# A change to a kernel

A Trainium2 kernel in Tile for eight cores. Each change is traced through the code before it is run; then its result is given, and at the end why.

## The inputs

From the reference program:

~~~python
D_MODEL = 1024
BATCH = 1
SEQ = 512
DEPTH = 1
HEAD_DIM = 64
N_ATT_HEADS = 6
N_KV_GROUPS = 2
ATT_WIDTH = N_ATT_HEADS * HEAD_DIM
KV_WIDTH = N_KV_GROUPS * HEAD_DIM
N_IDX_HEADS = 8
IDX_DIM = 32
TOPK_MAX = 256
Q_BLOCK = 128
CONV_CHANNELS = 384
SHORT_CONV_K = 3
N_CROSS_HEADS = 4
CROSS_WIDTH = N_CROSS_HEADS * HEAD_DIM
MEM_LEN = 256
N_BRANCHES = 3
D_FF = 2816
FFN_CONV_K = 3
ROPE_THETA = 500000.0
ROPE_FRACTION = 4
NORM_EPS = 1e-6
PROJ_SIZES = (ATT_WIDTH, KV_WIDTH, KV_WIDTH, N_IDX_HEADS * IDX_DIM, IDX_DIM, N_IDX_HEADS,
              3 * CONV_CHANNELS, CROSS_WIDTH, N_BRANCHES * D_MODEL)
PROJ_WIDTH = sum(PROJ_SIZES)
kernel_name = "hybrid_dsa_shortconv_memxattn_convffn"
_drawn_inputs = setup_float32
def setup_float32(seed: int = 0) -> dict:
    key = jax.random.key(0)
    ks = jax.random.split(key, 20)
    def w(k, shape, fan_in):
        return jax.random.normal(k, shape, jnp.float32) * fan_in ** -0.5
    def gain(k, shape):
        return 1.0 + 0.02 * jax.random.normal(k, shape, jnp.float32)
    return {
        "x": jax.random.normal(ks[0], (BATCH, SEQ, D_MODEL), jnp.float32),
        "mem": jax.random.normal(ks[1], (BATCH, MEM_LEN, D_MODEL), jnp.float32),
        "g_mix": gain(ks[2], (DEPTH, D_MODEL)),
        "w_in": w(ks[3], (DEPTH, D_MODEL, PROJ_WIDTH), D_MODEL),
        "b_gate": 0.02 * jax.random.normal(ks[4], (DEPTH, N_BRANCHES * D_MODEL), jnp.float32),
        "conv_w_short": w(ks[5], (DEPTH, SHORT_CONV_K, CONV_CHANNELS), SHORT_CONV_K),
        "w_att_out": w(ks[6], (DEPTH, ATT_WIDTH, D_MODEL), ATT_WIDTH),
        "w_conv_out": w(ks[7], (DEPTH, CONV_CHANNELS, D_MODEL), CONV_CHANNELS),
        "w_mem_out": w(ks[8], (DEPTH, CROSS_WIDTH, D_MODEL), CROSS_WIDTH),
        "w_o": w(ks[9], (DEPTH, D_MODEL, D_MODEL), D_MODEL),
        "g_mem": gain(ks[10], (DEPTH, D_MODEL)),
        "w_mem_kv": w(ks[11], (DEPTH, D_MODEL, 2 * CROSS_WIDTH), D_MODEL),
        "g_ffn": gain(ks[12], (DEPTH, D_MODEL)),
        "w_up": w(ks[13], (DEPTH, D_MODEL, 2 * D_FF), D_MODEL),
        "conv_w_ffn": w(ks[14], (DEPTH, FFN_CONV_K, 2 * D_FF), FFN_CONV_K),
        "w_down": w(ks[15], (DEPTH, D_FF, D_MODEL), D_FF),
        "g_final": gain(ks[16], (D_MODEL,)),
    }
def setup_float32(seed=0):
    import zlib
    import numpy as np
    out = dict(_drawn_inputs(seed))
    spreads = {}
    factors = {'b_gate': 8.0, 'g_mem': 8.0, 'g_ffn': 4.328, 'g_final': 2.864}
    for name, (base, spread) in spreads.items():
        noise = np.random.default_rng([zlib.crc32(name.encode()), seed]).standard_normal(out[name].shape)
        drawn = base * np.exp(spread * noise) if base else spread * noise
        out[name] = __import__('jax').numpy.asarray(drawn.astype(out[name].dtype))
    for name, factor in factors.items():
        out[name] = (out[name] * factor).astype(out[name].dtype)
    return out
def setup_inputs():
    return {k: jnp.asarray(v).astype(jnp.bfloat16) for k, v in setup_float32(0).items()}
~~~

## The kernel

This version passes the check below. Parts that the changes do not touch are left out, as marked.

~~~python
import ml_dtypes
import numpy as np
import concourse.bass as bass
from concourse import mybir
from concourse.mybir import ActivationFunctionType as F
from concourse.mybir import AluOpType as A
AX = mybir.AxisListType.X
BF = mybir.dt.bfloat16
F32 = mybir.dt.float32
EPS = 1e-6
BIG = 1e30
T8 = 8
ROUNDS = 5
TOPK = 128
THETA = 500000.0
def input_shard_spec():
    ax = ("core_a", "core_b", "hbm")
    return {
        "w_down": (None, ax, None),
        "mem": (None, ax, None),
    }
def _tables():
    p = np.arange(128)
    ident = np.eye(128, dtype=np.float32)
    j16 = (p[:, None] % 16 == p[None, :] % 16).astype(np.float32)
    cb = np.concatenate([ident, -ident * BIG, j16], axis=1)
    pair = (p[:, None] % 32 == p[None, :] % 32).astype(np.float32)
    mtq = np.zeros((128, 16), np.float32)
# ... lines 29 to 40 left out
    mask = np.zeros((8, 128, 128), np.float32)
    rope = np.zeros((8, 64, 48), np.float32)
    fa = (np.float32(THETA) ** (-np.arange(8, dtype=np.float32) / np.float32(8))).astype(np.float32)
    fi = (np.float32(THETA) ** (-np.arange(4, dtype=np.float32) / np.float32(4))).astype(np.float32)
    for c in range(8):
# ... lines 46 to 50 left out
        ai = (pos[:, None] * fi[None, :]).astype(np.float32).astype(np.float64)
        rope[c] = np.concatenate(
            [np.cos(aa), np.cos(aa), -np.sin(aa), np.sin(aa),
             np.cos(ai), np.cos(ai), -np.sin(ai), np.sin(ai)], 1)
    return cb.astype(ml_dtypes.bfloat16), cf, mask.astype(ml_dtypes.bfloat16), rope
def kernel(tc, ins, outs):
    nc = tc.nc
    G = [list(range(8))]
# ... lines 59 to 61 left out
    mask_d = nc.inline_tensor(maskv, name="mask_d")
    rope_d = nc.inline_tensor(ropev, name="rope_d")
    NCF = cfv.shape[1]
    pid = nc.sync.partition_id()
    V, S, P, PE = nc.vector, nc.scalar, nc.gpsimd, nc.tensor
    w_in = ins["w_in"][0]
    NOSYNC = mybir.DependencyInfo(mybir.DependencyClass.NoSync, mybir.DependencyReason.DATA)
    SYNC = mybir.DependencyInfo(mybir.DependencyClass.Sync, mybir.DependencyReason.DATA)
    with tc.sbuf_pool(name="sb", bufs=1) as sb, tc.psum_pool(name="ps", bufs=1) as ps:
        def T(name, shape, dt=BF, tag=None, bufs=1):
            if tag is None:
                return sb.tile(shape, dt, name=name)
            return sb.tile(shape, dt, name=name, tag=tag, bufs=bufs)
        def T5(name, shape):
            return T(name, shape, F32, tag="f512", bufs=5)
        def PS(name, tag, shape=(128, 512), dt=F32):
            bufs = {"S": 3, "a": 2, "g": 2, "t": 1}[tag]
            return ps.tile(list(shape), dt, name=name, tag=tag, bufs=bufs)
        kiT_src, kiT_all = T("kiT_src", [32, 64]), T("kiT_all", [32, 8, 64])
        hsrc, hT_all = T("hsrc", [128, 512]), T("hT_all", [128, 8, 512])
        qkT, kT_all = T("qkT", [128, 4, 4, 16]), T("kT_all", [128, 8, 64])
        kT_src = T("kT_src", [128, 64])
        vq_bf, v_all = T("vq_bf", [128, 384]), T("v_all", [128, 4, 128])
        kmT_src, kmT_all = T("kmT_src", [128, 64]), T("kmT_all", [128, 8, 64])
        vm_src, vm_all = T("vm_src", [32, 256]), T("vm_all", [128, 2, 256])
# ... lines 87 to 89 left out
        h2_all = [T(f"h2_all{i}", [128, 8, 256]) for i in range(2)]
        d_src = [None, None]
        d_all = [T(f"d_all{i}", [128, 8, 256]) for i in range(2)]
        o_src = [T(f"o_src{i}", [128, 256]) for i in range(2)]
        o_all = [T(f"o_all{i}", [128, 2, 4, 256]) for i in range(2)]
        big = []
        def ld(out, in_, lag=3):
            i = nc.sync.dma_start(out=out, in_=in_)
            if len(big) >= lag:
                tc.add_manual_dep(i.ins, big[-lag].ins.name, SYNC, reason="bounded loads in flight")
            big.append(i)
        cb = T("cb", [128, 384])
        S.dma_start(out=cb[:, 0:128], in_=cb_d[:, 0:128])
        w_idx = T("w_idx", [128, 8, 296], tag="wi")
        def ld_idx(eng, h):
            eng.dma_start(out=w_idx[:, 2 * h:2 * h + 2, :],
                          in_=w_in[256 * h:256 * h + 256, 640:936].rearrange("(k p) n -> p k n", p=128))
        ld_idx(S, 0)
        S.preload_act_table(F.Exp)
        vec = T("vec", [32, 128])
        vec2 = T("vec2", [32, 128])
        zt = T("zt", [128, 512])
        V.memset(zt[:], 0.0)
        V.memset(vec[:], 0.0)
        V.memset(vec2[:], 0.0)
        zrow = zt[0:1, :]
        x2 = T("x2", [128, 1024])
        xv = ins["x"][0].rearrange("(b c i) d -> c b i d", b=4, c=8, i=16)
        gmr = T("gmr", [8, 128])
        nc.sync.dma_start(out=gmr[:], in_=ins["g_mix"][0].rearrange("(k p) -> k p", p=128))
        nc.sync.dma_start(out=x2[0:64, :], in_=xv[bass.ds(pid, 1)])
        for h in range(1, 4):
            ld_idx(nc.sync, h)
        rope = T("rope", [64, 48], F32)
        nc.sync.dma_start(out=rope[:], in_=rope_d[bass.ds(pid, 1)])
        cf = T("cf", [128, NCF], F32)
        nc.sync.dma_start(out=cf[:], in_=cf_d[:, :])
        nc.sync.dma_start(out=cb[:, 128:384], in_=cb_d[:, 128:384])
        w_qkv = T("w_qkv", [128, 8, 640])
        for h in range(4):
            ld(w_qkv[:, 2 * h:2 * h + 2, :],
               w_in[256 * h:256 * h + 256, 0:640].rearrange("(k p) n -> p k n", p=128))
        mask = T("mask", [128, 128])
        nc.sync.dma_start(out=mask[:], in_=mask_d[bass.ds(pid, 1)])
        memr = T("memr", [32, 1024])
        nc.sync.dma_start(out=memr[:], in_=ins["mem"][0])
        nc.sync.dma_start(out=vec[8:16, :], in_=ins["g_mem"][0].rearrange("(k p) -> k p", p=128))
        nc.sync.dma_start(out=vec[16:19, :],
                          in_=ins["b_gate"][0].rearrange("(c j p) -> c j p", c=8, p=128)[bass.ds(pid, 1)])
        nc.sync.dma_start(out=vec[19:22, 0:48],
                          in_=ins["conv_w_short"][0].rearrange("t (c p) -> c t p", c=8)[bass.ds(pid, 1)])
        w_g = T("w_g", [128, 8, 384])
        gw = w_in[:, 2344:5416].rearrange("(k p) (c n) -> c p k n", p=128, c=8)
        for h in range(2):
            ld(w_g[:, 4 * h:4 * h + 4, :], gw[bass.ds(pid, 1), :, 4 * h:4 * h + 4, :])
        w_c = T("w_c", [128, 8, 3, 48])
        for k in (1, 2, 0):
            ld(w_c[:, :, k, :], w_in[:, 936 + 384 * k:936 + 384 * k + 384]
               .rearrange("(k p) (c n) -> c p k n", p=128, c=8)[bass.ds(pid, 1)])
        w_mkv = T("w_mkv", [128, 8, 512], tag="wm")
        def ld_mkv(half):
            for h in range(2):
                ld(w_mkv[:, 4 * h:4 * h + 4, 256 * half:256 * half + 256],
                   ins["w_mem_kv"][0][512 * h:512 * h + 512, 256 * half:256 * half + 256]
                   .rearrange("(k p) n -> p k n", p=128))
        ld_mkv(0)
        w_qc = T("w_qc", [128, 8, 256], tag="wqc")
        for h in range(2):
# ... lines 158 to 171 left out
        for h in range(8):
            ld(w_o[:, h, :], ins["w_o"][0][128 * h:128 * h + 128, :], lag=3)
        nc.sync.dma_start(out=vec2[0:8, :], in_=ins["g_ffn"][0].rearrange("(k p) -> k p", p=128))
        for gv in range(2):
            cw = ins["conv_w_ffn"][0][:, gv * 2816:(gv + 1) * 2816].rearrange("t (c n) -> c t n", c=8)
            r0 = 8 + gv * 9
            for j, m in enumerate((128, 128, 96)):
                nc.sync.dma_start(out=vec2[r0 + 3 * j:r0 + 3 * j + 3, 0:m], in_=cw[bass.ds(pid, 1), :, 128 * j:128 * j + m])
        w_up = T("w_up", [128, 8, 2, 352])
        for gv in range(2):
            uv = ins["w_up"][0][:, gv * 2816:(gv + 1) * 2816].rearrange("(k p) (c n) -> c p k n", p=128, c=8)
            for h in range(4):
                ld(w_up[:, 2 * h:2 * h + 2, gv, :], uv[bass.ds(pid, 1), :, 2 * h:2 * h + 2, :], lag=4)
        w_up_last = big[-1]
        w_d = T("w_d", [128, 3, 1024], tag="wm")
        late = []
        for j_, m_ in enumerate((128, 128, 96)):
            late.append(nc.sync.dma_start(out=w_d[0:m_, j_, :], in_=ins["w_down"][0][128 * j_:128 * j_ + m_, :]))
        gfin = T("gfin", [128, 256])
        for q in range(4):
            gl = nc.sync.dma_start(out=gfin[32 * q:32 * q + 32, :],
                              in_=ins["g_final"][256 * q:256 * q + 256].partition_broadcast(32))
            late.append(gl)
        ident, nident = cb[:, 0:128], cb[:, 128:256]
        j16b = cb[:, 256:384]
        j16f, pair, mtq, btg = cf[:, 0:128], cf[:, 128:256], cf[:, 256:272], cf[:, 272:276]
        NT = ROUNDS + 1
# ... lines 199 to 204 left out
        ) as cc:
            sems = list(cc.sems)
            def send(dst, src, **kw):
                s = sems.pop(0)
                n = cc.remote_dma_broadcast_einops(dst, src, remote_sem=s, **kw)
                return s, n, dst
            def recv(h):
                cc.wait_inc(h[0], h[1], acquire=[h[2]])
            order = tc.manual_schedule(engines={mybir.EngineType.PE})
            order.__enter__()
            def warm(n, tag="S"):
                dm = PS("dm", tag)
                for _ in range(n):
                    PE.matmul(dm[:], lhsT=zt[:, 0:128], rhs=zt[:], start=True, stop=True)
            warm(5)
            vps = PS("vps", "t", (128, 64), BF)
            PE.transpose(vps[:, 0:8], gmr[:], ident[0:8, 0:8])
            gmix = T("gmix", [128, 8], F32)
            V.tensor_copy(gmix[:], vps[:, 0:8])
            warm(2)
            nhalf = T("nhalf", [128, 1], F32)
            V.memset(nhalf[:], -0.5)
            def rstd_of(name, mean, p0, p1, eps=True, link=lambda e, i: None):
                r = T(name, [128, 1], F32)
                if eps:
                    ms = T(name + "_ms", [128, 1], F32)
                    link("V", V.tensor_scalar(out=ms[p0:p1], in0=mean, scalar1=EPS, scalar2=None, op0=A.add))
                    mean = ms[p0:p1]
                P.tensor_tensor(out=r[p0:p1], in0=mean, in1=nhalf[p0:p1], op=A.pow)
                return r
            def mean_eps(name, ss_):
                pp = PS(name, "t", (128, 4))
                PE.matmul(pp[:, 0:1], lhsT=pair, rhs=ss_, start=True, stop=True)
                return pp[:, 0:1]
            junk = T("junk", [128, 1024])
            ss = T("ss", [128, 1], F32)
            S.activation(out=junk[0:64], in_=x2[0:64, :], func=F.Square, scale=1.0 / 32, accum_out=ss[0:64])
            rstd = rstd_of("rstd", ss[0:64], 0, 64)
            xps = PS("xps", "a", (128, 8, 64), BF)
            for k in range(8):
                PE.transpose(xps[:, k, :], x2[0:64, k * 128:(k + 1) * 128], ident[0:64, 0:64])
            warm(1)
            xg = T("xg", [128, 8, 64])
            for h in range(2):
                V.tensor_tensor(out=xg[:, 4 * h:4 * h + 4], in0=xps[:, 4 * h:4 * h + 4],
                                in1=gmix[:, 4 * h:4 * h + 4].unsqueeze(2).to_broadcast([128, 4, 64]), op=A.mult)
            pi = PS("pi", "a")
            for k in range(8):
                PE.matmul(pi[0:64, 0:296], lhsT=xg[:, k, :], rhs=w_idx[:, k, :], start=k == 0, stop=k == 7)
            rt = T("rt", [64, 48], F32)
            V.tensor_scalar(out=rt[:], in0=rope[:], scalar1=rstd[0:64, :], scalar2=None, op0=A.mult)
            def do_rope(name, src, nh, half, c, s_, outs_, behind=lambda i: None):
                a = T(name + "_a", [64, nh, 2 * half], F32)
                b = T(name + "_b", [64, nh, 2 * half], F32)
                behind(V.tensor_tensor(out=a[:], in0=src[:, :, 0:2 * half],
                                in1=c.unsqueeze(1).to_broadcast([64, nh, 2 * half]), op=A.mult))
                behind(V.tensor_tensor(out=b[:, :, 0:half], in0=src[:, :, half:2 * half],
                                in1=s_[:, 0:half].unsqueeze(1).to_broadcast([64, nh, half]), op=A.mult))
                behind(V.tensor_tensor(out=b[:, :, half:2 * half], in0=src[:, :, 0:half],
                                in1=s_[:, half:2 * half].unsqueeze(1).to_broadcast([64, nh, half]), op=A.mult))
                for o, sl in outs_:
                    behind(V.tensor_tensor(out=o, in0=sl(a), in1=sl(b), op=A.add))
            qi_bf = T("qi_bf", [64, 9, 32])
            piv = pi[0:64, 0:288].rearrange("p (h d) -> p h d", d=32)
            S.activation(out=qi_bf[:, :, 8:32], in_=piv[:, :, 8:32], func=F.Copy, scale=rstd[0:64, :])
            do_rope("ri", piv, 9, 4, rt[:, 32:40], rt[:, 40:48], [(qi_bf[:, :, 0:8], lambda z: z[:])])
            wi = T("wi", [64, 8], F32)
            V.tensor_scalar(out=wi[:], in0=pi[0:64, 288:296], scalar1=rstd[0:64, :], scalar2=None, op0=A.mult)
            warm(3)
            ips = PS("ips", "a", (32, 9, 64), BF)
            for h in [8] + list(range(8)):
                PE.transpose(ips[:, h, :], qi_bf[:, h, :], ident[0:64, 0:64])
            V.tensor_copy(kiT_src[:], ips[:, 8, :])
            h_ki = send(kiT_all[:], kiT_src[:], repeat="R p f -> S p R f")
            qiT = T("qiT", [32, 4, 8, 16])
            V.tensor_copy(qiT[:].rearrange("p b h i -> p h b i"), ips[:, 0:8, :].rearrange("p h (b i) -> p h b i", b=4))
            wa = T("wa", [64, 8, 16], F32)
            V.tensor_tensor(out=wa[:], in0=mtq[0:64].unsqueeze(1).to_broadcast([64, 8, 16]),
                            in1=wi[:].unsqueeze(2).to_broadcast([64, 8, 16]), op=A.mult)
            wps = PS("wps", "t", (128, 4))
            PE.matmul(wps[:], lhsT=wa[:].rearrange("p a b -> p (a b)"), rhs=btg[0:64, :], start=True, stop=True)
            wcl = T("wcl", [128, 4], F32)
            V.tensor_copy(wcl[:], wps[:])
            wsel = T("wsel", [128, 3, 128])
            for g in (2, 1, 0):
                V.tensor_scalar(out=wsel[:, g, :], in0=j16b, scalar1=wcl[:, g + 1:g + 2], scalar2=None, op0=A.mult)
            jm = {1: j16b}
            for f in (9, 81):
                t_ = T(f"jm{f}", [128, 128])
                V.tensor_scalar(out=t_[:], in0=j16b, scalar1=float(f), scalar2=None, op0=A.mult)
                jm[f] = t_[:]
            def diag(name, r, n, behind=None):
                hi, lo = T(name + "h", [n, n]), T(name + "l", [n, n])
                i1 = V.tensor_scalar(out=hi[:], in0=ident[0:n, 0:n], scalar1=r[0:n, :], scalar2=None, op0=A.mult)
                i2 = V.scalar_tensor_tensor(out=lo[:], in0=ident[0:n, 0:n], scalar=r[0:n, :], in1=hi[:], op0=A.mult,
                                            op1=A.subtract)
                if behind:
                    behind(i1)
                    behind(i2)
                return hi, lo
            dx = diag("dx", rstd, 64)
            hps = PS("hps", "g", (128, 8, 64))
            for k in range(8):
                for e in range(2):
                    PE.matmul(hps[:, k, :], lhsT=x2[0:64, k * 128:(k + 1) * 128], rhs=dx[e][:], start=e == 0, stop=e == 1)
            V.tensor_tensor(out=hsrc[:].rearrange("p (k t) -> p k t", k=8), in0=hps[:],
                            in1=gmix[:].unsqueeze(2).to_broadcast([128, 8, 64]), op=A.mult)
            h_h = send(hT_all[:], hsrc[:], repeat="R p f -> S p R f")
            hv = hT_all[:].rearrange("p r (k t) -> p k r t", k=8)
            hn = hT_all[:].rearrange("p r (k b i) -> p k b r i", k=8, b=4)
            hd = {}
            kn = kT_all[:].rearrange("p r (b i) -> p b r i", b=4)
            pts, prs, dgs = [None] * 4, [None] * 4, [None] * 4
            rstdb = T("rstdb", [128, 1], F32)
            V.tensor_copy(rstdb[64:128, :], rstd[0:64, :])
            waiting = {}
            def defer(name, fn):
                waiting[name] = fn
            def pop(*names):
                for n_ in names or list(waiting):
                    if n_ in waiting:
                        waiting.pop(n_)()
            def qkv():
                pq = PS("pq", "g")
                pv = pq
                for k in range(8):
                    PE.matmul(pq[0:64, :], lhsT=xg[:, k, :], rhs=w_qkv[:, k, 0:512], start=k == 0, stop=k == 7,
                              skip_group_check=True)
                    PE.matmul(pv[64:128, 0:128], lhsT=xg[:, k, :], rhs=w_qkv[:, k, 512:640], start=k == 0, stop=k == 7,
                              skip_group_check=True)
                    if k < 7:
                        yield
                qkp = T("qkp", [64, 4, 2, 64])
                pqv = pq[0:64, :].rearrange("p (h d) -> p h d", d=64)
                def rope():
                    after(S.activation(out=qkp[:, 3, :, 16:64], in_=pqv[:, 6:8, 16:64], func=F.Copy, scale=rstd[0:64, :]), "S")
                    after(S.activation(out=qkp[:, 0:3, :, 16:64], in_=pqv[:, 0:6, 16:64].rearrange("p (g j) d -> p j g d", g=2),
                                 func=F.Copy, scale=rstd[0:64, :]), "S")
                    do_rope("ra", pqv, 8, 8, rt[:, 0:16], rt[:, 16:32],
                                          [(qkp[:, 3, :, 0:16], lambda z: z[:, 6:8, :]),
                                           (qkp[:, 0:3, :, 0:16], lambda z: z[:, 0:6, :].rearrange("p (g j) d -> p j g d", g=2))],
                                          after)
                    after(S.activation(out=vq_bf[64:128, 0:128], in_=pv[64:128, 0:128], func=F.Copy, scale=rstdb[64:128, :]), "S")
                defer("rope", rope)
                yield
                kps = PS("kps", "g", (128, 4, 64), BF)
                for j in (3, 0, 1, 2):
                    PE.transpose(kps[:, j, :], qkp[:, j].rearrange("p g d -> p (g d)"), ident[0:64, 0:64])
                V.tensor_copy(kT_src[:], kps[:, 3, :])
                V.tensor_copy(qkT[:].rearrange("p b j i -> p j b i"), kps[:].rearrange("p j (b i) -> p j b i", b=4))
                hd["v"] = send(v_all[:], vq_bf[64:128, 0:128], repeat="R (b i) f -> S (R i) b f", sizes=dict(b=4, i=16))
                hd["k"] = send(kT_all[:], kT_src[:], repeat="R p f -> S p R f")
                yield
            def last_gate():
                tg = T5("tg2", [128, 512])
                pgs = [PS(f"pg2{e}", "g", (128, 256)) for e in range(2)]
                for e in range(2):
                    sl = slice(256 * e, 256 * e + 256)
                    for k in range(8):
                        PE.matmul(pgs[e][:], lhsT=w_g[:, k, 256:384], rhs=hv[:, k, 4 * e:4 * e + 4], start=k == 0, stop=k == 7,
                                  skip_group_check=True)
                    chain("S", S.activation(out=tg[:, sl], in_=pgs[e][:], func=F.Tanh, scale=0.5, bias=hbg[:, 2:3]))
                    P.tensor_scalar(out=g_src[:, 4 * e:4 * e + 4, 128:192], in0=tg[:, sl].rearrange("p (s t) -> p s t", s=4),
                                    scalar1=0.5, scalar2=0.5, op0=A.mult, op1=A.add)
                hd["g"] = send(g_all[:], g_src[:], rearrange="R p S f -> S p R f")
                yield
            def gates(js):
                for j in js:
                    pg = PS(f"pg{j}", "g")
                    for k in range(8):
                        PE.matmul(pg[:], lhsT=w_g[:, k, 128 * j:128 * j + 128], rhs=hv[:, k], start=k == 0, stop=k == 7)
                        if k < 7:
                            yield
                    tg = T5(f"tg{j}", [128, 512])
                    a_ = S.activation(out=tg[:], in_=pg[:], func=F.Tanh, scale=0.5, bias=hbg[:, j:j + 1])
                    if j:
                        chain("S", a_)
                    P.tensor_scalar(out=g_src[:, :, 64 * j:64 * j + 64], in0=tg[:].rearrange("p (s t) -> p s t", s=8),
                                    scalar1=0.5, scalar2=0.5, op0=A.mult, op1=A.add)
                    yield
            def logits(g):
                w = 128 * (g + 1)
                lg = PS(f"lg{g}", "gaSa"[g])
                for hg in range(2):
                    sl = slice(64 * hg, 64 * hg + 64)
                    PE.matmul(lg[sl, 0:w], lhsT=qkT[sl, g].rearrange("p j i -> p (j i)"), rhs=kn[sl, 0:g + 1],
                              start=True, stop=False, skip_group_check=True)
                if g == 0:
                    PE.matmul(lg[:, 0:128], lhsT=ident, rhs=mask[:], start=False, stop=True, skip_group_check=True)
                lgs[g] = lg
            lgs, mxs = [None] * 4, [None] * 4
            def unselect(g):
                w = 128 * (g + 1)
                nm = T(f"nm{g}", [128, w], tag="rn", bufs=3)
                if g == 3:
                    i_ = V.tensor_scalar(out=nm[:], in0=sc[g][:, 0:w], scalar1=th[:, g - 1, ROUNDS:NT], scalar2=None, op0=A.is_lt)
                else:
                    i_ = V.tensor_scalar(out=nm[:], in0=sc[g][:, 0:w], scalar1=th[:, g - 1, ROUNDS:NT], scalar2=0.0,
                                         op0=A.add, op1=A.is_lt)
                chain("V", i_)
                PE.matmul(lgs[g][:, 0:w], lhsT=nident, rhs=nm[:], start=False, stop=True, skip_group_check=True)
            def rowmax(g, link=True):
                w = 128 * (g + 1)
# ... lines 408 to 414 left out
                sm = T(f"sm{g}", [128, 1], F32)
                e_ = S.activation(out=pr[:], in_=lgs[g][:, 0:w], func=F.Exp, scale=0.125, bias=mx[:], accum_out=sm[:])
                if link:
                    chain("S", e_)
                prs[g], mxs[g] = pr, sm
            def rowdiag(g, link=True):
                i1 = V.reciprocal(out=mxs[g][:], in_=mxs[g][:])
                dg = T(f"dg{g}", [128, 128])
                i2 = V.tensor_scalar(out=dg[:], in0=ident, scalar1=mxs[g][:], scalar2=None, op0=A.mult)
                if link:
                    chain("V", i1)
                    chain("V", i2)
                dgs[g] = dg
            def attend_b(g):
                pt = PS(f"pt{g}", "t" if g == 3 else "S", (128, 4, 128))
                for b in range(g + 1):
                    PE.matmul(pt[:, b, :], lhsT=prs[g][:, 128 * b:128 * b + 128], rhs=dgs[g][:], start=True, stop=True)
                prT = T(f"prT{g}", [128, g + 1, 128])
                if g in (0, 2):
                    chain("V", V.tensor_copy(prT[:], pt[:, 0:g + 1, :]))
                else:
                    chain("S", S.copy(prT[:], pt[:, 0:g + 1, :]))
                pts[g] = prT
            def first_block():
                recv(hd["v"])
                recv(hd["k"])
                logits(0)
                yield
                defer("mx0", lambda: rowmax(0))
                yield
                yield
                logits(3)
                logits(1)
                hd["lg3"] = True
                yield
            def memory_kv():
                ssm = T("ssm", [32, 1], F32)
                sqm = S.activation(out=junk[0:32, :], in_=memr[:], func=F.Square, scale=1.0 / 32, accum_out=ssm[:])
                tc.add_manual_dep(sqm.ins, hd["rlast"].ins.name, NOSYNC, reason="behind the scores")
                rstm = rstd_of("rstm", ssm[:], 0, 32)
                yield
                dm_ = diag("dmem", rstm, 32, lambda i: chain("V", i))
                yield
                mps = PS("mps", "g", (128, 8, 32))
# ... lines 459 to 461 left out
                mT = T("mT", [128, 8, 32])
                V.tensor_tensor(out=mT[:], in0=mps[:], in1=gmem.unsqueeze(2).to_broadcast([128, 8, 32]), op=A.mult)
                yield
                pk = PS("pk", "g", (128, 2, 32))
# ... lines 466 to 481 left out
            def memory_q():
# ... lines 483 to 491 left out
                yield
                defer("qcT", lambda: chain("V", V.tensor_tensor(out=qcT[:, 1], in0=pqc[:], in1=qcT[:, 0], op=A.subtract)))
                yield
            def short_conv():
# ... lines 496 to 504 left out
                V.memset(z[:, 0:2], 0.0)
                defer("z", lambda: chain("V", V.tensor_tensor(out=z[:, 2:514], in0=pc[0:48, :], in1=u_sb[:], op=A.mult)))
                yield
                pcb = PS("pcb", "a", (128, 256))
# ... lines 509 to 523 left out
                for e in range(2):
                    sl = slice(64 * e, 64 * e + 48)
                    V.tensor_tensor(out=c_src[:].rearrange("p s (b i) -> p b s i", b=4)[:, 2 * e:2 * e + 2],
                                    in0=pcc[sl, :].rearrange("p (b s i) -> p b s i", b=2, s=8),
                                    in1=bg[sl, :].rearrange("p (b s i) -> p b s i", b=2, s=8), op=A.mult)
                hd["c"] = send(c_all[:], c_src[:], rearrange="R (b i) S f -> S (R i) b f", sizes=dict(b=3, i=16))
                yield
            def memory_attention():
# ... lines 532 to 535 left out
                for hp in range(2):
                    for h2 in range(2):
                        sl = slice(64 * h2, 64 * h2 + 64)
                        for e in range(2):
                            PE.matmul(pml[sl, hp, :], lhsT=qcT[sl, e, hp, :], rhs=kmv[sl, hp], start=e == 0, stop=e == 1)
                    yield
                mm = T("mm", [128, 2], F32)
                chain("V", V.tensor_reduce(out=mm[:], in_=pml[:], axis=AX, op=A.max))
                chain("V", V.tensor_scalar(out=mm[:], in0=mm[:], scalar1=-0.125, scalar2=None, op0=A.mult))
                pmx = T("pmx", [128, 2, 256])
                msum = T("msum", [128, 2], F32)
                for hp in range(2):
                    chain("S", S.activation(out=pmx[:, hp, :], in_=pml[:, hp, :], func=F.Exp, scale=0.125,
                                            bias=mm[:, hp:hp + 1], accum_out=msum[:, hp:hp + 1]))
                    yield
                after(V.reciprocal(out=msum[:], in_=msum[:]))
                mdg = T("mdg", [128, 2, 128])
                for hp in range(2):
                    V.tensor_scalar(out=mdg[:, hp, :], in0=ident, scalar1=msum[:, hp:hp + 1], scalar2=None, op0=A.mult)
                yield
                pmt = PS("pmt", "g", (128, 4, 128))
# ... lines 557 to 565 left out
                for hp in range(2):
                    for h2 in range(2):
                        sl = slice(64 * h2, 64 * h2 + 64)
                        for m in range(2):
                            PE.matmul(pmo[sl, hp, :], lhsT=vm_all[:, m, 128 * hp + 64 * h2:128 * hp + 64 * h2 + 64],
                                      rhs=pmT[:, hp * 2 + m, sl], start=m == 0, stop=m == 1)
                moT = T("moT", [128, 2, 64])
                chain("V", V.tensor_copy(moT[:], pmo[:]))
# ... lines 574 to 579 left out
            def mem_out():
                pym = PS("pym", "g", (128, 8, 64))
                for d in range(8):
                    for k in range(2):
                        PE.matmul(pym[:, d, :], lhsT=w_mo[:, k, 128 * d:128 * d + 128], rhs=hd["moT"][:, k, :],
                                  start=k == 0, stop=k == 1)
                pyx["m"] = pym
            def conv_out():
                recv(hd["c"])
                pyc = PS("pyc", "g", (128, 8, 64))
                for d in range(8):
                    for r in range(3):
                        PE.matmul(pyc[:, d, :], lhsT=w_co[:, r, 128 * d:128 * d + 128], rhs=c_all[:, r, :],
                                  start=r == 0, stop=r == 2)
                pyx["c"] = pyc
            kv, cv = memory_kv(), short_conv()
            def more(gen, n):
                for _ in range(n):
                    next(gen, None)
            def chained():
                def some(gen, n):
                    for _ in range(n):
                        if next(gen, "end") == "end":
                            return
                        yield
# ... lines 605 to 633 left out
            def fill(n):
                for _ in range(n):
                    next(work, None)
            last = {}
            def chain(eng, i):
                if eng in last:
                    tc.add_manual_dep(i.ins, last[eng].ins.name, NOSYNC, reason="search order")
                last[eng] = i
            def after(i, eng="V"):
                if eng in last:
                    tc.add_manual_dep(i.ins, last[eng].ins.name, NOSYNC, reason="behind the search's ops so far")
# ... lines 645 to 648 left out
            TB = T("TB", [128, 3, NT + 1], F32)
            with tc.high_priority():
# ... lines 651 to 653 left out
                for g in (3, 2, 1):
# ... lines 655 to 661 left out
                    else:
                        rlast = S.activation(out=rel[g][:], in_=xx[g][:, 0:w], func=F.Relu)
                    t0 = w if g < 3 else 0
                    if g < 3:
                        thp[g] = sc[g][:, t0:t0 + NT]
                        PE.matmul(thp[g], lhsT=zrow[:, 0:128], rhs=zrow[:, 0:NT], start=True, stop=False, skip_group_check=True)
                hd["rlast"] = rlast
            fill(2)
            with tc.high_priority():
                for g in (3, 2, 1):
                    w = 128 * (g + 1)
                    PE.matmul(sc[g][:, 0:w], lhsT=wsel[:, g - 1, :], rhs=rel[g][:], start=g == 3, stop=True,
                              skip_group_check=True)
                    if g == 3:
                        thp[g] = PS("thp", "t")[:, 0:NT]
                        PE.matmul(thp[g], lhsT=zrow[:, 0:128], rhs=zrow[:, 0:NT], start=True, stop=False, skip_group_check=True)
                    R_[g] = T(f"R{g}", [128, 1], F32)
                def bracket(g):
                    w = 128 * (g + 1)
                    chain("V", V.tensor_reduce(out=R_[g][:], in_=sc[g][:, 0:w], axis=AX, op=A.max, apply_absolute_value=True))
                    chain("V", V.tensor_scalar(out=TB[:, g - 1, :], in0=tbc[:, g - 1, :], scalar1=R_[g][:], scalar2=None,
                                               op0=A.mult))
            def masked(g):
                w = 128 * (g + 1)
                with tc.high_priority():
                    PE.matmul(sc[g][:, w - 128:w], lhsT=ident, rhs=mask[:], start=False, stop=True, skip_group_check=True)
            th = T("th", [128, 3, NT], F32)
            cnt = T("cnt", [128, 3, ROUNDS], F32)
# ... lines 690 to 692 left out
            VOTE = [(81, 81), (9, 81), (1, 81), (1, 9), (1, 1)]
            def count(g, k):
                with tc.high_priority():
                    w = 128 * (g + 1)
                    cur = TB[:, g - 1, 0:1] if k == 0 else th[:, g - 1, k:k + 1]
                    c = cnt[:, g - 1, k:k + 1]
                    if g == 3:
                        chain("V", V.tensor_scalar(out=jv[:, 0:w], in0=sc[g][:, 0:w], scalar1=cur, scalar2=0.0, op0=A.is_ge,
                                                   op1=A.add, accum_out=c))
                    else:
                        chain("S", S.activation(out=ja[:, 0:w], in_=sc[g][:, 0:w], func=F.Sign, bias=cur, accum_out=c))
            with tc.high_priority():
                bracket(3)
# ... lines 706 to 712 left out
            count(1, 0)
            v1ps = PS("v1ps", "a", (128, 32), BF)
            PE.transpose(v1ps[:], vec[:, :], ident[0:32, 0:32])
            vt = T("vt", [128, 32], F32)
            V.tensor_copy(vt[:], v1ps[:])
# ... lines 718 to 721 left out
            for t in range(3):
                P.tensor_scalar(out=dw[:, t, :], in0=ident[0:48, 0:48], scalar1=wsc[0:48, t:t + 1], scalar2=None, op0=A.mult)
            with tc.high_priority():
                bracket(2)
            fill(2)
            masked(2)
            def vote(g, k):
                with tc.high_priority():
                    c0 = TOPK - 0.5 if g == 3 else 2 * TOPK - 0.5 - 128 * (g + 1)
                    chain("V", V.tensor_scalar(out=bw[:, g - 1, k:k + 1], in0=cnt[:, g - 1, k:k + 1], scalar1=c0,
                                               scalar2=float(VOTE[k][1]), op0=A.is_ge, op1=A.mult))
                    PE.matmul(thp[g][:, k + 1:NT], lhsT=jm[VOTE[k][0]],
                                         rhs=bw[:, g - 1, k:k + 1].to_broadcast([128, NT - 1 - k]),
                                         start=False, stop=k == ROUNDS - 1, skip_group_check=True)
            def step(g, k):
                with tc.high_priority():
                    chain("V", V.scalar_tensor_tensor(out=th[:, g - 1, k + 1:k + 2], in0=thp[g][:, k + 1:k + 2],
                                                      scalar=TB[:, g - 1, NT:NT + 1], in1=TB[:, g - 1, k + 1:k + 2],
                                                      op0=A.mult, op1=A.add))
            if True:
                NF = 3
                for k in range(ROUNDS):
# ... lines 744 to 754 left out
                    vote(2, k)
                    pop({0: "rope"}.get(k, "-"))
                    if k < ROUNDS - 1:
                        fill(NF)
# ... lines 759 to 794 left out
            def weighted(c):
                pao = PS(f"pao{c}", "S", (128, 3, 32))
                for g in (2 * c + 1, 2 * c):
                    for hg in range(2):
                        sl = slice(64 * hg, 64 * hg + 64)
                        for b in range(g + 1):
                            PE.matmul(pao[sl, :, 16 * (g % 2):16 * (g % 2) + 16], lhsT=v_all[:, b, sl],
                                      rhs=pts[g][:, b, 64 * hg:64 * hg + 48], start=b == 0, stop=b == g,
                                      skip_group_check=True)
                chain("V", V.tensor_copy(oT[:, :, 32 * c:32 * c + 32], pao[:]))
            px = [PS(f"px{c}", "S") for c in range(2)]
            mg_a = T("mg_a", [128, 8, 64])
            mg = T("mg", [128, 8, 64])
            def rows(c, lhsT, rhs, first=False):
                for q in range(4):
                    PE.matmul(px[c][32 * q:32 * q + 32, 0:256], lhsT=lhsT, rhs=rhs[:, 256 * q:256 * q + 256],
                              start=first, stop=False, skip_group_check=True)
            def base(c):
                rows(c, ident[0:64, 32 * c:32 * c + 32], x2[0:64, :], True)
            def selected():
                pyx["a"] = []
                for e in range(2):
                    pya = PS(f"pya{e}", "a", (128, 4, 64))
                    for d in range(4):
                        for j in range(3):
                            PE.matmul(pya[:, d, :], lhsT=w_ao[:, j, 512 * e + 128 * d:512 * e + 128 * d + 128],
                                      rhs=oT[:, j, :], start=j == 0, stop=j == 2)
                    pyx["a"].append(pya)
            def add_selected(c):
                ts_ = slice(32 * c, 32 * c + 32)
                for e in range(2):
                    d4 = slice(4 * e, 4 * e + 4)
                    chain("V", V.tensor_tensor(out=mg_a[:, d4, ts_], in0=pyx["a"][e][:, :, ts_], in1=gt[:, d4, ts_], op=A.mult))
                    if c == 0:
                        chain("V", V.tensor_tensor(out=mg[:, d4, ts_], in0=mg_m[:, d4, ts_], in1=mg_a[:, d4, ts_], op=A.add))
                if c:
                    plus(mg, mg_m, mg_a, c)
            def total(c, ks):
                for k in ks:
                    rows(c, mg[:, k, 32 * c:32 * c + 32], w_o[:, k, :])
# ... lines 835 to 838 left out
            def norm_a(c):
                sq2[c] = S.activation(out=junk[:, 0:256], in_=px[c][:, 0:256], func=F.Square, scale=1.0 / 32, accum_out=ss2[:, c:c + 1])
            def norm_b(c):
                rst = rstd_of(f"rst2{c}", mean_eps(f"pp{c}", ss2[:, c:c + 1]), 0, 128, link=chain)
                chain("V", V.tensor_copy(xb[:, c, :], px[c][:, 0:256]))
                V.tensor_scalar(out=dg2[:, c, :], in0=ident, scalar1=rst[:], scalar2=None, op0=A.mult)
            def norm_c(c):
                hp_ = PS(f"hp{c}", "g", (128, 2, 4, 32))
                for e in range(2):
                    PE.matmul(hp_[:, e].rearrange("p q t -> p (q t)"), lhsT=xb[:, c, 128 * e:128 * e + 128], rhs=dg2[:, c, :],
                              start=True, stop=True)
                hop[c] = V.tensor_tensor(out=h2src[c][:].rearrange("p (e q t) -> p e q t", e=2, q=4), in0=hp_[:],
                                in1=gfv.unsqueeze(3).to_broadcast([128, 2, 4, 32]), op=A.mult)
                h_h2[c] = send(h2_all[c][:], h2src[c][:], repeat="R p f -> S p R f")
            with tc.high_priority():
# ... lines 854 to 858 left out
            with tc.high_priority():
                def gated(o, src, j0, c):
                    ts_ = slice(32 * c, 32 * c + 32)
                    chain("V", V.tensor_tensor(out=o[:, :, ts_], in0=src[:, :, ts_], in1=gt[:, j0:j0 + 8, ts_], op=A.mult))
                def plus(o, a, b, c):
                    ts_ = slice(32 * c, 32 * c + 32)
                    chain("V", V.tensor_tensor(out=o[:, :, ts_], in0=a[:, :, ts_], in1=b[:, :, ts_], op=A.add))
                mem_out()
# ... lines 867 to 874 left out
            with tc.high_priority():
                total(0, range(8))
            v2ps = PS("v2ps", "g", (128, 32), BF)
            PE.transpose(v2ps[:], vec2[:, :], ident[0:32, 0:32])
            vt2 = T("vt2", [128, 32], F32)
# ... lines 880 to 883 left out
            def wf(gv, t, j):
                r = 8 + gv * 9 + 3 * j + t
                return vt2[:, r:r + 1]
# ... lines 887 to 897 left out
            tc.add_manual_dep(pre.ins, sq2[1].ins.name, NOSYNC, reason="behind the last use of the exp set")
# ... lines 899 to 902 left out
            tc.add_manual_dep(w_up_last.ins, hop[0].ins.name, SYNC, reason="behind the exchange of the FFN's input")
            for l_ in late:
                tc.add_manual_dep(l_.ins, hop[1].ins.name, SYNC, reason="behind the exchange of the FFN's input")
# ... lines 906 to 963 left out
                def last():
                    for e in range(2):
                        p_ = PS(f"pdl{e}", "ta"[e], (128, 256))
                        for j in range(3):
                            av, m = act[c][j]
                            for q in range(4):
                                PE.matmul(p_[32 * q:32 * q + 32, :], lhsT=av[0:m, 6 + e, :],
                                          rhs=w_d[0:m, j, 256 * q:256 * q + 256], start=j == 0, stop=j == 2,
                                          skip_group_check=True)
                        (V.tensor_copy if e else S.copy)(d_src[c][:, 6 + e, :], p_[:])
# ... lines 974 to 984 left out
            def gather(c):
                recv(h_d[c])
                for r in range(8):
                    PE.matmul(px[c][:, 0:256], lhsT=ident, rhs=d_all[c][:, r, :], start=False, stop=r == 7,
                              skip_group_check=True)
# ... lines 990 to 1018 left out
            for c in range(2):
                for b in range(2):
# ... lines 1021 to 1023 left out
                    if b and not c:
                        tc.add_manual_dep(st.ins, o_stt[0].ins.name, SYNC, reason="behind the exchange of the second half")
~~~

## The check

Each version is built for the chip and then run in the instruction-level simulator with its race detector on. The run must end, and the outputs must be finite and agree with the reference within bounds. A version can fail by a data race, a semaphore race, a deadlock, NaN or inf, wrong values, a read of memory that it has not written, or a refusal by the build. The simulator fills memory that was never written with NaN and refuses most reads of bytes that still belong to an earlier tile. Tile gives a tile its slot at its first write; tiles of one tag take their slots in the order in which the code first writes them, while other ready work may be reordered; a deadlock over slots is found when the kernel is built. The race detector takes semaphore waits and drains, with what follows from them, as order. Queue order serves between TensorE's matmuls and transposes, except in the row-tile case below; on another engine it does not order a compute instruction's write after an earlier compute instruction's read, whatever the distance. It also counts as data races, when nothing orders them, two engines on one PSUM bank and 32-partition quadrant, reads included; two matmuls from different row tiles of one tiling mode into one bank and quadrant; and two Pool instructions in which different Q7 cores both read or both write the same 16 partitions, the cores being counted from each operand's start partition. A wait on an engine's compute instruction covers its earlier compute instructions. Most reads of SBUF or PSUM bytes last written under another tensor's name are refused, padding included.

## Change 1, to the kernel above

~~~diff
--- before.py
+++ after.py
@@ -120,8 +120,9 @@
         nc.sync.dma_start(out=x2[0:64, :], in_=xv[bass.ds(pid, 1)])
         for h in range(1, 4):
             ld_idx(nc.sync, h)
-        rope = T("rope", [64, 48], F32)
-        nc.sync.dma_start(out=rope[:], in_=rope_d[bass.ds(pid, 1)])
+        rope = T("rope", [128, 48], F32)
+        for e in range(2):
+            nc.sync.dma_start(out=rope[64 * e:64 * e + 64, :], in_=rope_d[bass.ds(pid, 1)])
         cf = T("cf", [128, NCF], F32)
         nc.sync.dma_start(out=cf[:], in_=cf_d[:, :])
         nc.sync.dma_start(out=cb[:, 128:384], in_=cb_d[:, 128:384])
@@ -251,23 +252,23 @@
             pi = PS("pi", "a")
             for k in range(8):
                 PE.matmul(pi[0:64, 0:296], lhsT=xg[:, k, :], rhs=w_idx[:, k, :], start=k == 0, stop=k == 7)
-            rt = T("rt", [64, 48], F32)
-            V.tensor_scalar(out=rt[:], in0=rope[:], scalar1=rstd[0:64, :], scalar2=None, op0=A.mult)
-            def do_rope(name, src, nh, half, c, s_, outs_, behind=lambda i: None):
-                a = T(name + "_a", [64, nh, 2 * half], F32)
-                b = T(name + "_b", [64, nh, 2 * half], F32)
+            rt = T("rt", [128, 48], F32)
+            V.tensor_scalar(out=rt[0:64], in0=rope[0:64], scalar1=rstd[0:64, :], scalar2=None, op0=A.mult)
+            def do_rope(n, name, src, nh, half, c, s_, outs_, behind=lambda i: None):
+                a = T(name + "_a", [n, nh, 2 * half], F32)
+                b = T(name + "_b", [n, nh, 2 * half], F32)
                 behind(V.tensor_tensor(out=a[:], in0=src[:, :, 0:2 * half],
-                                in1=c.unsqueeze(1).to_broadcast([64, nh, 2 * half]), op=A.mult))
+                                in1=c.unsqueeze(1).to_broadcast([n, nh, 2 * half]), op=A.mult))
                 behind(V.tensor_tensor(out=b[:, :, 0:half], in0=src[:, :, half:2 * half],
-                                in1=s_[:, 0:half].unsqueeze(1).to_broadcast([64, nh, half]), op=A.mult))
+                                in1=s_[:, 0:half].unsqueeze(1).to_broadcast([n, nh, half]), op=A.mult))
                 behind(V.tensor_tensor(out=b[:, :, half:2 * half], in0=src[:, :, 0:half],
-                                in1=s_[:, half:2 * half].unsqueeze(1).to_broadcast([64, nh, half]), op=A.mult))
+                                in1=s_[:, half:2 * half].unsqueeze(1).to_broadcast([n, nh, half]), op=A.mult))
                 for o, sl in outs_:
                     behind(V.tensor_tensor(out=o, in0=sl(a), in1=sl(b), op=A.add))
             qi_bf = T("qi_bf", [64, 9, 32])
             piv = pi[0:64, 0:288].rearrange("p (h d) -> p h d", d=32)
             S.activation(out=qi_bf[:, :, 8:32], in_=piv[:, :, 8:32], func=F.Copy, scale=rstd[0:64, :])
-            do_rope("ri", piv, 9, 4, rt[:, 32:40], rt[:, 40:48], [(qi_bf[:, :, 0:8], lambda z: z[:])])
+            do_rope(64, "ri", piv, 9, 4, rt[0:64, 32:40], rt[0:64, 40:48], [(qi_bf[:, :, 0:8], lambda z: z[:])])
             wi = T("wi", [64, 8], F32)
             V.tensor_scalar(out=wi[:], in0=pi[0:64, 288:296], scalar1=rstd[0:64, :], scalar2=None, op0=A.mult)
             warm(3)
@@ -316,7 +317,9 @@
             kn = kT_all[:].rearrange("p r (b i) -> p b r i", b=4)
             pts, prs, dgs = [None] * 4, [None] * 4, [None] * 4
             rstdb = T("rstdb", [128, 1], F32)
-            V.tensor_copy(rstdb[64:128, :], rstd[0:64, :])
+            for e in range(2):
+                V.tensor_copy(rstdb[64 * e:64 * e + 64, :], rstd[0:64, :])
+            V.tensor_scalar(out=rt[64:128, 0:32], in0=rope[64:128, 0:32], scalar1=rstdb[64:128, :], scalar2=None, op0=A.mult)
             waiting = {}
             def defer(name, fn):
                 waiting[name] = fn
@@ -326,30 +329,31 @@
                         waiting.pop(n_)()
             def qkv():
                 pq = PS("pq", "g")
-                pv = pq
                 for k in range(8):
-                    PE.matmul(pq[0:64, :], lhsT=xg[:, k, :], rhs=w_qkv[:, k, 0:512], start=k == 0, stop=k == 7,
+                    wq = w_qkv[:, k, 0:384].rearrange("p (g j d) -> p j g d", g=2, j=3)
+                    PE.matmul(pq[0:64, 0:256], lhsT=xg[:, k, :], rhs=wq[:, 0:2], start=k == 0, stop=k == 7,
                               skip_group_check=True)
-                    PE.matmul(pv[64:128, 0:128], lhsT=xg[:, k, :], rhs=w_qkv[:, k, 512:640], start=k == 0, stop=k == 7,
+                    PE.matmul(pq[64:128, 0:128], lhsT=xg[:, k, :], rhs=wq[:, 2], start=k == 0, stop=k == 7,
+                              skip_group_check=True)
+                    PE.matmul(pq[64:128, 128:384], lhsT=xg[:, k, :], rhs=w_qkv[:, k, 384:640], start=k == 0, stop=k == 7,
                               skip_group_check=True)
                     if k < 7:
                         yield
-                qkp = T("qkp", [64, 4, 2, 64])
-                pqv = pq[0:64, :].rearrange("p (h d) -> p h d", d=64)
+                qkp = T("qkp", [128, 2, 2, 64])
+                pqv = pq[:, 0:256].rearrange("p (h d) -> p h d", d=64)
                 def rope():
-                    after(S.activation(out=qkp[:, 3, :, 16:64], in_=pqv[:, 6:8, 16:64], func=F.Copy, scale=rstd[0:64, :]), "S")
-                    after(S.activation(out=qkp[:, 0:3, :, 16:64], in_=pqv[:, 0:6, 16:64].rearrange("p (g j) d -> p j g d", g=2),
-                                 func=F.Copy, scale=rstd[0:64, :]), "S")
-                    do_rope("ra", pqv, 8, 8, rt[:, 0:16], rt[:, 16:32],
-                                          [(qkp[:, 3, :, 0:16], lambda z: z[:, 6:8, :]),
-                                           (qkp[:, 0:3, :, 0:16], lambda z: z[:, 0:6, :].rearrange("p (g j) d -> p j g d", g=2))],
-                                          after)
-                    after(S.activation(out=vq_bf[64:128, 0:128], in_=pv[64:128, 0:128], func=F.Copy, scale=rstdb[64:128, :]), "S")
+                    after(S.activation(out=qkp[:, :, :, 16:64], in_=pqv[:, :, 16:64].rearrange("p (j g) d -> p j g d", g=2),
+                                       func=F.Copy, scale=rstdb[:]), "S")
+                    do_rope(128, "ra", pqv, 4, 8, rt[:, 0:16], rt[:, 16:32],
+                            [(qkp[:, :, :, 0:16], lambda z: z[:].rearrange("p (j g) d -> p j g d", g=2))], after)
+                    after(S.activation(out=vq_bf[64:128, 0:128], in_=pq[64:128, 256:384], func=F.Copy,
+                                       scale=rstdb[64:128, :]), "S")
                 defer("rope", rope)
                 yield
                 kps = PS("kps", "g", (128, 4, 64), BF)
                 for j in (3, 0, 1, 2):
-                    PE.transpose(kps[:, j, :], qkp[:, j].rearrange("p g d -> p (g d)"), ident[0:64, 0:64])
+                    sl = slice(64 * (j // 2), 64 * (j // 2) + 64)
+                    PE.transpose(kps[:, j, :], qkp[sl, j % 2].rearrange("p g d -> p (g d)"), ident[sl, sl])
                 V.tensor_copy(kT_src[:], kps[:, 3, :])
                 V.tensor_copy(qkT[:].rearrange("p b j i -> p j b i"), kps[:].rearrange("p j (b i) -> p j b i", b=4))
                 hd["v"] = send(v_all[:], vq_bf[64:128, 0:128], repeat="R (b i) f -> S (R i) b f", sizes=dict(b=4, i=16))
~~~

### Trace

1. The diff, hunk by hunk.
   - `rope` grows from [64, 48] to [128, 48] and is loaded by two DMAs, one for partitions 0-63 and one for 64-127.
   - `rt` grows to [128, 48], with its first half written as before. `do_rope` takes a partition count `n`, and the "ri" call passes 64.
   - `rstdb` is now filled in both halves. A new VectorE op writes `rt[64:128, 0:32]`.
   - In `qkv`, bank `pq` (tag "g") now holds three groups: [0:64, 0:256], [64:128, 0:128] and [64:128, 128:384].
   - `qkp` becomes [128, 2, 2, 64]. One ScalarE copy and one 128-partition rope replace the split forms, and the V copy reads `pq[64:128, 256:384]`.
   - The four transposes into `kps` (tag "g") take operands from partitions 0-63 or 64-127, with `ident[sl, sl]`.

2. Are all bytes of `rope` and `rt` written before they are read? The loop `rope[64 * e:64 * e + 64, :]` covers partitions 0-63 and 64-127. `rt[0:64]` has all 48 columns, which serves "ri" at 32:48 and "ra" at 0:32. `rt[64:128, 0:32]` is written from `rope[64:128, 0:32]` and `rstdb[64:128, :]`. "ra" uses `rt[:, 0:16]` and `rt[:, 16:32]`, so it never touches the unwritten 64:128, 32:48. Tile tracks these dependencies.

3. Is `rstdb` complete for `scale=rstdb[:]`? For e=0 the copy fills 0-63 and for e=1 it fills 64-127, both from `rstd[0:64, :]`. The second half repeats the tokens, which is right because partitions 64-127 of `pq` hold the same 64 tokens.

4. Column layout. `w_qkv[:, k, 0:384].rearrange("p (g j d) -> p j g d", g=2, j=3)` has steps of 64 for j, 192 for g and 1 for d. `wq[:, 0:2]` has 2·2·64 = 256 columns and `wq[:, 2]` has 128. `w_qkv[:, k, 384:640]` is K (128) then V (128).
   - The upper half of `pq` is j=0, j=1. The lower half is j=2, K, V.
   - `pqv` takes columns 0:256 as four heads, "(j g)". So `qkp[0:64, 0]` is j=0, `qkp[0:64, 1]` is j=1, `qkp[64:128, 0]` is j=2 and `qkp[64:128, 1]` is K.
   - The transposes use `sl = 64 * (j // 2)` and index `j % 2`: j=3 gives K, and j=0, 1, 2 give the query parts. The indexing agrees.

5. Operands of the rope ops. `a` and `b` are [128, 4, 16] float32 and start at partition 0. The first ops read one PSUM input and one SBUF input, and the final add reads two SBUF inputs from the same start quadrant. The in-place view "(j g)" of `z[:]` is [128, 2, 2, 16] and matches `qkp[:, :, :, 0:16]`. These operands are legal. `ra_a` shrinks from 512 to 256 bytes per partition, so space is no question here.

6. Accumulation in `pq`. Do the three groups disturb one another's written-bits? The first group sits in quadrants 0 and 1, apart from the others. The other two both sit in quadrants 2 and 3 of the same 2 KiB bank and both carry `start=k == 0`.
   - k=0: the [64:128, 0:128] matmul clears the bits of the bank there, writes x0·w0 and sets bits on columns 0:128. Then the [64:128, 128:384] matmul, also `start`, clears the bits of the whole bank in quadrants 2 and 3, columns 0:128 included, and sets only 128:384.
   - k=1: the 0:128 matmul has `start=False` and finds clear bits, so it overwrites. The k=0 product is lost. The 128:384 matmul accumulates.
   - k=4 and k=7: both accumulate. Columns 0:128 finish with the sum over k=1..7, and columns 128:384 with k=0..7.
   
   The Trainium skill's page on PSUM says exactly this of two open groups in one bank and quadrant: the second `first_mm` makes the first group's next matmul overwrite, with no error. `skip_group_check=True` means the group check does not speak up. So the j=2 query heads, two of six, lack one eighth of their contraction. The values are finite and wrong, and this would show only when the outputs are compared.

7. The transposes into `kps`. `kps` is [128, 4, 64] bf16, 512 bytes per partition, one bank. Each transpose takes a [64 partitions, 128] input and writes [128, 64], all four quadrants of that bank. Order of issue:
   - j=3: `qkp[64:128, 1]`, `ident[64:128, 64:128]`, contraction on rows 64-127, so row tile 64.
   - j=0: `qkp[0:64, 0]`, rows 0-63, row tile 0.
   - j=1: row tile 0.
   - j=2: `qkp[64:128, 0]`, row tile 64.

   All four use 64 rows and 128 columns, one tiling mode. Before the change all four read partitions 0-63, one row tile, and queue order sufficed.

8. Does anything order j=3 before j=0, or j=1 before j=2? They write different columns (192:256 against 0:64), but the rule goes by bank and quadrant. The PE schedule gives only issue order. All read `qkp`, whose writers ran before the first of them, so no wait on another engine falls between whose producer followed j=3. `V.tensor_copy(kT_src[:], kps[:, 3, :])` comes after all four, and no later transpose waits on it. The Trainium skill's PSUM page says that different row tiles cannot access one PSUM bank at the same time and that software must synchronise them. Tile's own cover leaves out two TensorE writes from different row tiles into one bank. The pair therefore races.

9. Does the same shape occur elsewhere among printed lines, which would suggest it is tolerated? `logits` uses `qkT[sl, g]` with output `lg[sl, 0:w]`, so row tiles 0 and 64 go to different quadrants. The `pml[sl, hp, :]` matmuls pair likewise. Neither puts two row tiles on one quadrant, so step 8 is not closed by them.

10. Are the new reads of `pq` by ScalarE and VectorE a bank conflict? The V copy at `vq_bf[64:128, 0:128]` is the form used before with shifted columns, and its source columns 256:384 hold V by step 4. This closes.

11. Weighing. Two faults stand, both certain on every schedule: the row-tile race of step 8 and the lost k=0 product of step 6. The race should be reported as the run reaches the transposes, while the wrong values can be found only once outputs exist. The forecast is a failure by a data race on the bank of `kps`, with wrong values behind it.

Verdict before the run: it fails with a data race (chance of passing: 2 in 100).

### Result

The version failed with a data race.

~~~text
concourse.bass_interp.WorkerRaceCondition: Worker process crashed during simulation: 1 (exit code 1), 2 (exit code 1), 3 (exit code 1), 4 (exit code 1), 5 (exit code 1), 6 (exit code 1), 7 (exit code 1)
Worker 1 raised bass_rust.PsumBankConflict: PSUM bank conflict (core 0): PE WRITE(kps_510) and the earlier PE WRITE(kps_510) both use PSUM bank 7, partitions 0-31, and nothing orders them: the earlier instruction is PE instruction #249 and engine PE is only synchronized with PE instructions through #223. PSUM collision: two Tensor Engine matmuls from different row tiles (stationary operands at SBUF partitions 64 and 0, tiling mode 64x128) write the same PSUM bank quadrant (partitions 0-127 and 0-127) without ordering. The PE array runs different row tiles of one tiling mode concurrently; on tr [cut]
Prior Instruction I-511 :  PE Matmult out=[dt.bfloat16@kps_510_set+192:[[256, 128], [1, 64]]] in=[dt.bfloat16@cb_129_set+24640:[[384, 64], [1, 64]], dt.bfloat16@qkp_435_set+16512:[[256, 64], [1, 128]]] start_tensor_calc=True stop_tensor_calc=True is_transpose=True tile_size=(64, 128) tile_position=(64, 0) ldweights=False  layer=timed_kernel
Current Instruction I-512 :  PE Matmult out=[dt.bfloat16@kps_510_set:[[256, 128], [1, 64]]] in=[dt.bfloat16@cb_129_set:[[384, 64], [1, 64]], dt.bfloat16@qkp_435_set:[[256, 64], [1, 128]]] start_tensor_calc=True stop_tensor_calc=True is_transpose=True tile_size=(64, 128) tile_position=(0, 0) ldweights=False  layer=timed_kernel
Prior Instruction Traceback:
File "kernel.py", line 757, in kernel
fill(NF if k < ROUNDS - 1 else 2)
File "kernel.py", line 640, in fill
next(work, None)
File "kernel.py", line 619, in chained
yield from some(qk, 1)
File "kernel.py", line 606, in some
~~~

## Trying a fix

Step 8 found it: I-511 (j=3, row tile 64) and I-512 (j=0, row tile 0) write `kps_510`, bank 7, unordered. Transposing all 128 partitions of `qkp` at once leaves one row tile. Step 6's lost product is mended too: only the first `start` in quadrants 2 and 3 stays.

~~~diff
--- before.py
+++ after.py
@@ -336,5 +336,5 @@
                     PE.matmul(pq[64:128, 0:128], lhsT=xg[:, k, :], rhs=wq[:, 2], start=k == 0, stop=k == 7,
                               skip_group_check=True)
-                    PE.matmul(pq[64:128, 128:384], lhsT=xg[:, k, :], rhs=w_qkv[:, k, 384:640], start=k == 0, stop=k == 7,
+                    PE.matmul(pq[64:128, 128:384], lhsT=xg[:, k, :], rhs=w_qkv[:, k, 384:640], start=False, stop=k == 7,
                               skip_group_check=True)
                     if k < 7:
@@ -351,10 +351,11 @@
                 defer("rope", rope)
                 yield
-                kps = PS("kps", "g", (128, 4, 64), BF)
-                for j in (3, 0, 1, 2):
-                    sl = slice(64 * (j // 2), 64 * (j // 2) + 64)
-                    PE.transpose(kps[:, j, :], qkp[sl, j % 2].rearrange("p g d -> p (g d)"), ident[sl, sl])
-                V.tensor_copy(kT_src[:], kps[:, 3, :])
-                V.tensor_copy(qkT[:].rearrange("p b j i -> p j b i"), kps[:].rearrange("p j (b i) -> p j b i", b=4))
+                kps = PS("kps", "g", (128, 2, 128), BF)
+                for j in (1, 0):
+                    PE.transpose(kps[:, j, :], qkp[:, j].rearrange("p g d -> p (g d)"), ident)
+                V.tensor_copy(kT_src[:], kps[:, 1, 64:128])
+                for e in range(2):
+                    V.tensor_copy(qkT[:, :, 2 * e:2 * e + 2, :].rearrange("p b j i -> p j b i"),
+                                  kps[:, :, 64 * e:64 * e + 64].rearrange("p j (b i) -> p j b i", b=4))
                 hd["v"] = send(v_all[:], vq_bf[64:128, 0:128], repeat="R (b i) f -> S (R i) b f", sizes=dict(b=4, i=16))
                 hd["k"] = send(kT_all[:], kT_src[:], repeat="R p f -> S p R f")
~~~

Both transposes use all 128 rows, so queue order serves. Columns 64e of `kps[:, j]` hold part 2e+j, which the two copies place in `qkT`; K is part 3. At k=0 columns 128:384 find bits just cleared and overwrite, then accumulate. Bank count and first-write order of tag "g" stay. The remaining risk is a conflict or a changed schedule in left-out lines, which the early stop hid; a pass is likely. Chance of passing: 85 in 100.

The patched version passed the check.

The run confirms that the row-tile race is gone and the outputs agree; the patched version was not run on a chip. The patch cures the fault: one full-height transpose serves each pair of parts, with no added wait. It keeps the change's 128-partition layout and spends one more VectorE copy. The hunk in `pq`, which removes the second `start`, was not tested alone, so the pass does not prove it needed.

## Why change 1 failed

By the Trainium skill's PSUM page, row tiles of one mode may not use one bank at the same time and software must order them; Tile leaves TensorE pairs to queue order. Before the change every transpose into `kps` read partitions 0-63, one row tile. The hazard is real on a chip: the page measures error 1004, or silently wrong sums at one or two fp32 columns.

The trace in hindsight. The forecast of the failure was right. Steps 7 and 8 decided it and hold: they give the row tiles, the mode and the order of issue that the message prints.

Step 6's arithmetic agrees with the PSUM page: the second `start` clears the written-bits of columns 0:128, and k=1 overwrites. The first run stopped at the race, and the patched version removes that `start` together with the race. So no run shown tells whether the check would have reported the lost product. The page's rule is reason enough for that hunk.

To carry over. When a change moves some TensorE operands to other start partitions, check that matmuls or transposes from different row tiles of one tiling mode do not write the same PSUM bank and quadrant with only queue order between them.
